# A change to a kernel

A Trainium2 kernel in Tile. Each change is traced through the code before it is run; then its result is given, and at the end why.

## The inputs

From the reference program:

~~~python
D_MODEL = 1024
BATCH = 1
SEQ = 256
DEPTH = 1
CTX_LEN = 256
GRID_W = 64
N_HEADS = 8
HEAD_DIM = 64
D_ATTN = N_HEADS * 2 * HEAD_DIM
D_HYENA = D_MODEL
SHORT_CONV = 3
FILTER_EMB = 33
FILTER_ORDER = 64
DECAY_TARGET = 1e-2
FAST_DECAY_PCT = 0.3
SLOW_DECAY_PCT = 1.5
D_FF = 2816
ROPE_THETA = 10000.0
Q_BLOCK = 128
N_MOD = 9
N_PROJ = 3 * D_HYENA + 3 * D_ATTN + 2 * D_MODEL
SPLITS = (3 * D_HYENA, 3 * D_HYENA + D_ATTN, 3 * D_HYENA + 2 * D_ATTN, 3 * D_HYENA + 3 * D_ATTN)
EPS = 1e-6
RWKV_HEAD = 64
RWKV_HEADS = 8
RWKV_DIM = RWKV_HEADS * RWKV_HEAD
W_LORA = 64
A_LORA = 64
G_LORA = 128
DECAY_SCALE = math.exp(-0.5)
LNX_EPS = 64e-5
ATT_HEADS = 8
ATT_KV_HEADS = 2
ATT_HEAD = 64
ATT_DIM = ATT_HEADS * ATT_HEAD
KV_DIM = ATT_KV_HEADS * ATT_HEAD
WINDOW = 128
BLOCK = 128
NEG_INF = -1e30
N_EXPERTS = 16
CAPACITY_FACTOR = 2
EXPERT_FF = 1024
NORM_EPS = 1e-6
RWKV_COLS = 3 * RWKV_DIM + G_LORA + 2 * W_LORA + 2 * A_LORA
_drawn_inputs = setup_inputs
def setup_inputs(seed=0):
    out = dict(first_inputs(seed))
    for name, value in second_inputs(seed + 1).items():
        if name != "x":
            out[name + "_2"] = value
    return out
def setup_inputs(seed=0):
    import zlib
    import numpy as np
    out = dict(_drawn_inputs(seed))
    spreads = {}
    factors = {'norm_g': 3.218,
     'hy_conv_b': 47.46,
     'filt_b1': 5.152,
     'filt_b2': 4.894,
     'filt_b3': 3.166,
     'filt_freq': 8.0,
     'lambda_q1': 5.025,
     'lambda_k1': 7.134,
     'subln_g': 92.349,
     'w_up_f_2': 3.54,
     'w_up_b_2': 3.886,
     'k_k_2': 200.0,
     'ln_x_b_2': 7.825,
     'attn_sink_2': 14.864,
     'a_up_f_2': 2.703,
     'a_up_b_2': 2.935,
     'k_a_2': 3.783,
     'ln_x_w_2': 2.955}
    for name, (base, spread) in spreads.items():
        noise = np.random.default_rng([zlib.crc32(name.encode()), seed]).standard_normal(out[name].shape)
        drawn = base * np.exp(spread * noise) if base else spread * noise
        out[name] = jnp.asarray(drawn.astype(out[name].dtype))
    for name, factor in factors.items():
        out[name] = (out[name] * factor).astype(out[name].dtype)
    return out
~~~

## The kernel

This version passes the check below. Parts that the changes do not touch are left out, as marked.

~~~python
import itertools
import math
from contextlib import ExitStack
import numpy as np
import concourse.bass as bass
import concourse.tile as tile
from concourse import mybir
F32 = mybir.dt.float32
F32R = mybir.dt.float32r
BF16 = mybir.dt.bfloat16
U32 = mybir.dt.uint32
I32 = mybir.dt.int32
AF = mybir.ActivationFunctionType
ALU = mybir.AluOpType
AX = mybir.AxisListType
PSUM = bass.MemoryType.PSUM
T = 256
D = 1024
KT = 8
# ... lines 20 to 22 left out
TWO_PI_HI = 6.28125
TWO_PI_LO = 2.0 * math.pi - 6.28125
ROUND = 12582912.0
DECAY = math.exp(-0.5)
RAW, RAW2 = 27, 14
DIAG = 2
EARLY = 2
WEAVE = 4, 2, 1
NORM = 3
SQJ = 1
START = 9
# ... lines 34 to 40 stand in the diff
_PV = [
    ("c", 8), ("c_ctx", 8), ("b_ada", 72), ("norm_g", 48), ("hy_conv_w", 72), ("hy_conv_b", 24),
    ("hy_bias", 8), ("subln_g", 1), ("norm_mix_g_2", 8), ("mu_prev_2", 15), ("mu_next_2", 15),
    ("a0_f_2", 4), ("a0_b_2", 4), ("k_k_2", 4), ("k_a_2", 4), ("r_k_2", 4), ("ln_x_w_2", 4), ("ln_x_b_2", 4),
    ("norm_ffn_g_2", 8),
]
_PVO = {}
_n = 0
for _name, _w in _PV:
    _PVO[_name] = _n
# ... lines 51 to 54 left out
        self.tiles = tiles
    def __getitem__(self, i):
        return self.tiles[i[1]][i[0], i[2]]
class Net:
    def __init__(self, tc, A, out):
        self.tc, self.nc, self.A, self.out = tc, tc.nc, A, out
        self.es = ExitStack()
        self.cst = self.pool("cst", 1, side="left")
        self.psum_pool("ps1", mm=3, at=3, aux=2)
# ... lines 64 to 66 left out
        self.ident = self.cst.tile([128, 128], F32, name="ident")
        nc.scalar.dma_start(out=self.ident, in_=A["ident"])
# ... lines 69 to 71 left out
        self.eps = self.cst.tile([128, 1], F32, name="eps")
        nc.vector.memset(self.eps, EPS)
    def pool(self, name, bufs, space=None, side=None, es=None):
# ... lines 75 to 80 left out
    def psum_pool(self, name, **banks):
        if hasattr(self, "psx"):
            self.psx.close()
        self.psx = ExitStack()
        self.banks = banks
        self.ps = self.pool(name, 1, space=PSUM, es=self.psx)
    def pt(self, tag, shape):
        return self.ps.tile(shape, F32, name=tag, tag=tag, bufs=self.banks[tag])
    def p(self, name, i=0, n=1):
        o = _PVO[name] + i
        return self.pv[:, o:o + n]
    def mm(self, shape):
        return self.pt("mm", shape)
    def at(self, shape):
        return self.pt("at", shape)
    def aux(self, shape):
        return self.pt("aux" if "aux" in self.banks else "a0", shape)
# ... lines 98 to 103 left out
    def weights(self, src, ring=False):
        nc = self.nc
        kt, cols = src.shape[1:]
        raw = self.raw_tile() if ring else self.wp.tile([128, kt, cols], F32, name="raw", tag="raw", bufs=self.n_raw)
        nc.sync.dma_start(out=raw, in_=src)
# ... lines 109 to 111 left out
        for k in range(0, kt, n):
            self.split(raw[:, k:k + n], hi[:, k:k + n], lo[:, k:k + n])
        return hi, lo
    def split(self, src, hi, lo, eng=None):
        self.high = self.nc.scalar.copy(out=hi, in_=src)
        self.low = (eng or self.nc.vector).tensor_tensor(out=lo, in0=src, in1=hi.bitcast(F32), op=ALU.subtract)
    def mm3(self, ps, w, x, first, last):
        nc = self.nc
        nc.tensor.matmul(out=ps, lhsT=w[0], rhs=x[0], start=first, stop=False)
        nc.tensor.matmul(out=ps, lhsT=w[0], rhs=x[1], start=False, stop=False)
        nc.tensor.matmul(out=ps, lhsT=w[1], rhs=x[0], start=False, stop=last)
    def gemm(self, *args, **kw):
        for _ in self.gemm_steps(*args, **kw):
            pass
    def gemm_steps(self, src, x, n, consume, c0=0, c1=None, steps=1, ring=False):
        i = 0
        for c in range(c0, src.shape[0] if c1 is None else c1):
            hi, lo = self.weights(src[c], ring)
            kt, w = src.shape[2:]
            for m in range(w // 128):
                ps = self.mm([128, n])
                s = slice(m * 128, m * 128 + 128)
# ... lines 134 to 141 left out
    def run(steps):
        for _ in steps:
            pass
    @staticmethod
    def weave(main, side, per=1):
        for _ in main:
            for _ in range(per):
                next(side, None)
    def square_sum(self, x, out, table=False):
        nc = self.nc
        junk = self.wk.tile([128, 512], BF16, name="sqj", tag="sqj", bufs=SQJ)
        nc.scalar.activation(out=junk[:, 0:x.shape[-1]], in_=x, func=AF.Square, accum_out=out)
        if table:
            nc.scalar.activation(out=self.junk, in_=junk[:, 0:1], func=AF.Sqrt)
    def rstd(self, parts):
        nc = self.nc
        r = self.wk.tile([128, 1], F32, name="rstd", tag="rstd", bufs=6)
        if parts.shape[-1] > 1:
            nc.vector.tensor_reduce(out=r, in_=parts, axis=AX.X, op=ALU.add)
            parts = r
        nc.scalar.activation(out=r, in_=parts, func=AF.Sqrt, scale=1.0 / D, bias=self.eps)
        nc.vector.reciprocal(out=r, in_=r)
        return r
    def stats(self, n=1):
        return [self.wk.tile([128, 4], F32, name="stat", tag="stat", bufs=18) for _ in range(n)]
    def diagonal(self, col, pool=None):
        d = (pool or self.wk).tile([128, 128], F32, name="diag", tag="diag", bufs=4 if pool else DIAG)
        self.dins = self.nc.vector.tensor_scalar(out=d, in0=self.ident, scalar1=col, scalar2=None, op0=ALU.mult).ins
        return d
    def row(self, a, pool, tag, blocks):
        nc = self.nc
        part = self.wk.tile([128, 2, 8], F32R, name="rparts", tag="rparts")
        nc.vector.tensor_copy(out=part[:, 0], in_=a)
        nc.vector.tensor_tensor(out=part[:, 1], in0=a, in1=part[:, 0].bitcast(F32), op=ALU.subtract)
        ps = self.aux([16, 128])
        nc.tensor.transpose(out=ps, in_=part.bitcast(F32).rearrange("p a j -> p (a j)"), identity=self.ident)
        out = []
        for n in range(2):
# ... lines 180 to 184 left out
            out.append(pool.tile([128, 512], F32, name="row", tag=tag, bufs=2))
            nc.scalar.copy(out=out[n], in_=po)
        return out
    def turned(self, ps, s, k, diag):
        for tt, d in enumerate(diag):
            self.nc.tensor.matmul(out=ps[:, tt * 128:tt * 128 + 128], lhsT=s[tt][:, k * 128:k * 128 + 128], rhs=d, start=True, stop=True)
    def ada_start(self):
        nc = self.nc
        self.sc = self.wk.tile([128, 8, 2], F32, name="sc")
        for v, nm in enumerate(("c", "c_ctx")):
            nc.scalar.activation(out=self.sc[:, :, v], in_=self.p(nm, 0, 8), func=AF.Silu)
# ... lines 196 to 201 left out
        nc.vector.tensor_tensor(out=self.blocks, in0=self.ident[0:16, 0:8], in1=self.ident[0:16, 8:16], op=ALU.add)
    def ada_raw(self, chunk, q, half, pool, bufs):
        raw = pool.tile([128, 4, 256], F32, name="araw", tag="araw", bufs=bufs)
        self.nc.sync.dma_start(out=raw, in_=self.A["w_ada"][chunk * 4 + q, :, half * 4:half * 4 + 4, :])
        return raw
    def ada_pe(self, chunk, q, pool):
        nc = self.nc
        ps = self.at([2, 256])
        for half in range(2):
            raw = self.ada_raw(chunk, q, half, pool, 10)
# ... lines 212 to 214 left out
        row = pool.tile([2, 256], F32, name="arow", tag="arow", bufs=2)
# ... lines 216 to 222 left out
    def ada_steps(self, items, pool, bufs=2):
        nc = self.nc
        late = []
        def finish(chunk, q, accs):
            for v, acc in enumerate(accs):
                ps = self.aux([128, 2])
                for m in range(2):
                    nc.tensor.matmul(out=ps[:, m:m + 1], lhsT=acc[:, m * 128:m * 128 + 128], rhs=self.ones[:, 0:1],
                                     start=True, stop=True)
                o = chunk * 8 + q * 2
                nc.vector.tensor_tensor(out=self.mods[:, o:o + 2, v], in0=ps, in1=self.p("b_ada", o, 2), op=ALU.add)
        for chunk, q, nv in items:
            accs = [pool.tile([128, 256], F32, name="acc", tag="acc", bufs=4) for _ in range(nv)]
            for half in range(2):
                raw = self.ada_raw(chunk, q, half, pool, bufs)
# ... lines 238 to 252 left out
        for v, nm in enumerate(("c", "c_ctx")):
            self.nc.sync.dma_start(out=self.scr[v], in_=self.A[nm][0:1].partition_broadcast(128))
            self.nc.scalar.activation(out=self.scr[v], in_=self.scr[v], func=AF.Silu)
    def ada_late(self, pool, rows):
# ... lines 257 to 260 left out
        for chunk in range(2, 9):
            nv = 2 if chunk < 5 else 1
            part = pool.tile([128, 2, 8, 2], F32, name="apart", tag="apart", bufs=2)
            for j in range(8):
                raw = pool.tile([128, D], F32, name="araw", tag="araw", bufs=2)
# ... lines 266 to 286 left out
    def postnorm(self, s, y, sums, squares, which=(0, 1)):
        nc = self.nc
        for tt in which:
# ... lines 290 to 296 left out
    def products(self, s, y, out):
        junk = self.wk.tile([128, 512], BF16, name="syj", tag="syj")
        self.nc.vector.scalar_tensor_tensor(out=junk[:, 0:y.shape[-1]], in0=y, scalar=2.0, in1=s, op0=ALU.mult, op1=ALU.mult,
                                            accum_out=out[:, 1])
# ... lines 301 to 310 left out
        nc.vector.reciprocal(out=new[:, 2:3], in_=new[:, 2:3])
# ... lines 312 to 319 left out
    def prenorm(self, s, v, g, shift, scale, h, squares=None):
# ... lines 321 to 335 left out
    def ffn_hidden(self, l, h, y, n, pl, side=iter(())):
# ... lines 337 to 339 left out
        for part, nt in enumerate(FF_PARTS):
            hid = [pl.tile([128, nt, n], F32R, name=f"hid{i}", tag=f"hid{i}") for i in "hl"]
            for j in range(0, nt, 2):
# ... lines 343 to 345 left out
                for i, w in enumerate((wg, wu)):
                    for m in range(2):
# ... lines 348 to 351 left out
                        if i == 0:
                            a.append(pl.tile([128, n], F32, name="act", tag="act", bufs=2))
# ... lines 354 to 362 left out
            for c in range(2):
                w = self.weights(self.A[f"w_ff_out{l}{part}"][c])
                for tt in range(n // 128):
                    if c == 0 and tt < 2:
                        if tt == 0:
                            first = [self.out_tile(hid, w, i, 0, nt - 1) for i in range(2)]
# ... lines 369 to 378 left out
    def out_tile(self, hid, w, tt, k0=0, k1=None, ps=None):
# ... lines 380 to 386 left out
    def ffn_last(self, w, hid, y, t0, row, sums, out, sy=None):
        nc = self.nc
        for tt in range(2):
# ... lines 390 to 398 left out
    def first_ffn(self):
# ... lines 400 to 412 left out
        part = lambda x, i: [q[:, :, cut[i]] for q in x]
# ... lines 414 to 420 left out
        with ExitStack() as es2:
# ... lines 422 to 437 left out
            for q in range(4):
# ... lines 439 to 456 left out
                for j in range(2):
                    k = 2 * q + j
                    for i in range(2):
                        t = self.wk.tile([128, T], F32, name="nt", tag="nt", bufs=3)
                        nc.scalar.activation(out=t, in_=y[:, k, cut[i]], func=AF.Identity, scale=a[:, j, i:i + 1],
                                             bias=self.mods[:, k, i:i + 1])
# ... lines 463 to 466 left out
        hid = self.ffn_hidden(0, h, yt, 2 * T, pl, side)
        for _ in side:
            pass
        ctx = []
        for tt in range(2):
            ctx.append(pl.tile([128, D], F32, name="ctx", tag="araw", bufs=2))
            nc.sync.dma_start(out=ctx[tt], in_=self.A["xc"][1, :, tt])
        def norms(i, sums):
            s = (self.xs, ctx)[i]
            sq = self.stats(2)
# ... lines 477 to 483 left out
        sums = self.stats(4)
# ... lines 485 to 487 left out
        row = self.post_row(pl, "act", "rblocks", 1, 1, 2, 0.5)
# ... lines 489 to 494 left out
        for _ in side:
            pass
        es.close()
    def filters(self, pl, pf, h3):
        dft = []
        for i in range(2):
            dft.append([pl.tile([128, 2, 128], F32R, name=f"dft{i}{q}") for q in "hl"])
# ... lines 502 to 545 left out
        ps = self.aux([128, 2])
# ... lines 547 to 552 left out
    def hyena_filter(self, pl, h3, n, dft):
        nc = self.nc
        C, S = dft[0], dft[1]
        c0 = n * 256
        part = lambda nm: [pl.tile([128, 2, 256], F32R, name=f"{nm}{i}", tag=f"{nm}{i}") for i in "hl"]
# ... lines 558 to 596 left out
        nc.vector.reciprocal(out=rn[:, j0:j0 + 2], in_=rn[:, j0:j0 + 2])
# ... lines 598 to 612 left out
    def hyena_conv(self, pl, n, dft, u, ypre):
        nc = self.nc
        C, S, CT, ST = dft
        K, rn = self.hy[n]
        part = lambda nm: [pl.tile([128, 2, 512], F32R, name=f"{nm}{i}", tag=f"{nm}{i}") for i in "hl"]
        ut = part("ut")
        for tt in range(2):
# ... lines 620 to 793 left out
    def second_ffn(self):
        self.weight_pool(4, 3)
        with ExitStack() as es:
# ... lines 797 to 801 left out
            hid = self.ffn_hidden(1, h, y, T, pl)
# ... lines 803 to 808 left out
            last = self.ffn_last(w, hid, y, 0, row, sums, out, sy)
# ... lines 810 to 813 left out
    def attend(self, pa, qq, kk, v, g, o):
# ... lines 815 to 817 left out
        for m in range(2):
# ... lines 819 to 846 left out
            sq = self.wk.tile([128, T], F32, name="sq", tag="nt", bufs=3)
# ... lines 848 to 852 left out
        nc.vector.reciprocal(out=r, in_=r)
# ... lines 854 to 863 left out
    def block2(self):
        nc = self.nc
        A = self.A
# ... lines 867 to 871 left out
        gates = ph.tile([128, 16, T], F32, name="gates")
# ... lines 873 to 922 left out
        self.raw = self.pool("moe_raw", 1, side="right", es=self.raw_es)
        self.count = itertools.count()
        pc = self.pool("route_const", 1, side="right", es=self.raw_es)
        for nm, shape in (("iota", [128, T + 4]), ("stack", [64, 256]), ("slotmask", [16, 128])):
# ... lines 927 to 931 left out
        nc.vector.tensor_tensor(out=wr, in0=wr, in1=self.p("norm_ffn_g_2", 0, 8).unsqueeze(2).broadcast_to([128, KT, 16]), op=ALU.mult)
        self.ss = pc.tile([128, 2, 4], F32, name="ss")
        with ExitStack() as es2:
# ... lines 935 to 949 left out
            def logits(c, tt):
# ... lines 951 to 956 left out
                sq = pr.tile([128, T], F32, name="sq2", tag="sq2", bufs=2)
# ... lines 958 to 982 left out
        for nm, shape in (("rc", [128, 6, 128]), ("r64", [128, 9, 64]), ("d8", [128, 8])):
# ... lines 984 to 1000 left out
        A = self.A
# ... lines 1002 to 1024 left out
    def rwkv_keys(self, ur):
        nc = self.nc
        kk = self.kkn
        for p in range(4):
            nc.vector.tensor_scalar(out=kk[:, p, :], in0=ur[:, 4 + p, :], scalar1=self.p("k_k_2", p), scalar2=None, op0=ALU.mult)
            sq = self.wk.tile([128, T], F32, name="sq", tag="nt", bufs=3)
# ... lines 1031 to 1049 left out
    def lanes(self, pl, ur, q, kv, fill):
        nc = self.nc
        slots = []
        for i in range(4):
            L = {"i": i}
            for nm in ("bb", "kh"):
                L[nm] = pl.tile([128, 4, 128], F32, name=f"{nm}{i}")
                nc.gpsimd.memset(L[nm], 0.0)
            for nm in ("ab", "ak", "hb", "hk", "bt", "kt"):
                L[nm] = pl.tile([128, 4, 64], F32, name=f"{nm}{i}")
            for nm, shape in (("W", [128, 2, T]), ("kr", [128, 2, T]), ("Wv", [128, T]), ("t0", [128, T]), ("t1", [128, T]),
                              ("cp", [128, 4, 8]), ("nt", [128, 4, 8]), ("sub", [128, 4, 8]),
                              ("sm", [128, 16])):
                L[nm] = pl.tile(shape, F32, name=f"{nm}s{i}")
# ... lines 1064 to 1100 left out
    def lane(self, L, p, d, ur):
# ... lines 1102 to 1109 left out
        last = 63 if d == 0 else 0
        ps = PS([128, 2, T])
        for tt in range(2):
# ... lines 1113 to 1132 left out
        for dst, src in ((bb, t0), (kh, t1)):
# ... lines 1134 to 1136 left out
        for src, strict, incl in ((bb, ab, hb), (kh, ak, hk)):
# ... lines 1138 to 1146 left out
        first, cs = (0, slice(0, 3)) if d == 0 else (1, slice(1, 4))
        for src, dst in ((bb, bt), (kh, kt)):
# ... lines 1149 to 1155 left out
        ps = PS([128, 2, 4, 64])
# ... lines 1157 to 1167 left out
        order = list(range(4)) if d == 0 else [3, 2, 1, 0]
        for n, c in enumerate(order):
            X = ak[:, c, :]
# ... lines 1171 to 1178 left out
            if n < 3:
                ps = PS([128, 64])
                self.mm_heads(ps, bt[:, c, :], U[:, c, :])
                nx = order[n + 1]
# ... lines 1183 to 1187 left out
        ps = PS([128, 4, 64])
        for n, c in enumerate(order):
# ... lines 1190 to 1198 left out
    def mm_heads(self, ps, w, x, start=True, stop=True):
        for r in HEADS:
            self.nc.tensor.matmul(out=ps[r], lhsT=w[r], rhs=x[r], start=start, stop=stop)
    def inverse(self, L, d):
        nc = self.nc
        PS = lambda: self.pt(f"a{L['i']}", [128, 4, 64])
# ... lines 1205 to 1215 left out
        nc.vector.tensor_reduce(out=cp, in_=P.rearrange("p u (b t) -> p u t b", b=8), axis=AX.X, op=ALU.add)
        X = L["t0"].rearrange("p (u s t) -> p u s t", u=4, s=8)
        nc.vector.tensor_tensor(out=X, in0=cp.unsqueeze(2).broadcast_to([128, 4, 8, 8]),
                                in1=self.d8.unsqueeze(1).unsqueeze(3).broadcast_to([128, 4, 8, 8]), op=ALU.mult)
        ps = self.pt(f"a{L['i']}", [128, 4, 8, 8])
        nc.tensor.matmul(out=ps, lhsT=self.rc[:, 5, :], rhs=X, start=True, stop=True)
# ... lines 1222 to 1224 left out
        for n in range(7):
            s = n if d == 0 else 7 - n
            r = slice(s + 1, 8) if d == 0 else slice(0, s)
# ... lines 1228 to 1235 left out
        ps = self.pt(f"a{L['i']}", [64, 4, 128])
        for j in range(4):
            nc.tensor.transpose(out=ps[:, j, :], in_=NT[:, j, :], identity=self.ident)
# ... lines 1239 to 1248 left out
    def rwkv_out(self, L, p, ur):
        nc = self.nc
        rc = self.rc
        PS = lambda shape: self.pt(f"a{L['i']}", shape)
# ... lines 1253 to 1255 left out
        nc.vector.tensor_reduce(out=mean, in_=y, axis=AX.X, op=ALU.add)
        nc.vector.tensor_scalar(out=mean, in0=mean, scalar1=1.0 / 64, scalar2=None, op0=ALU.mult)
        nc.vector.tensor_tensor(out=y, in0=y, in1=b4(mean), op=ALU.subtract)
        sq = L["t0"].rearrange("p (c t) -> p c t", c=4)
        nc.scalar.activation(out=sq, in_=y, func=AF.Square)
        nc.vector.tensor_reduce(out=var, in_=sq, axis=AX.X, op=ALU.add)
        nc.scalar.activation(out=var, in_=var, func=AF.Sqrt, scale=1.0 / 64, bias=self.eps_ln)
        nc.vector.reciprocal(out=var, in_=var)
        nc.vector.tensor_tensor(out=y, in0=y, in1=b4(var), op=ALU.mult)
        yield
        ps = PS([128, T])
        for c in range(4):
            for hh in range(2):
                r = slice(64 * hh, 64 * hh + 64)
                nc.tensor.matmul(out=ps[r, c * 64:c * 64 + 64], lhsT=y[r, c, :], rhs=self.ident[r, r], start=True, stop=True)
# ... lines 1271 to 1278 left out
        ps = PS([128, T])
# ... lines 1280 to 1282 left out
        ps = PS([128, T])
# ... lines 1284 to 1293 left out
    def banded_values(self, pl, kv, L):
        nc = self.nc
        ps = self.pt(f"a{L['i']}", [128, 2, 128])
        for tt in range(2):
            nc.tensor.transpose(out=ps[:, tt, :], in_=kv[:, 1, tt * 128:tt * 128 + 128], identity=self.ident)
        nc.scalar.copy(out=self.v2, in_=ps)
    def banded(self, L, j, q, kv):
        nc = self.nc
        PS = lambda shape: self.pt(f"a{L['i']}", shape)
        for g in range(2):
            hd = 4 * g + j
            r = slice(64 * g, 64 * g + 64)
# ... lines 1306 to 1311 left out
            nc.vector.tensor_reduce(out=st[:, 0:2], in_=s, axis=AX.X, op=ALU.max)
            nc.vector.tensor_scalar(out=st[:, 0:2], in0=st[:, 0:2], scalar1=sink, scalar2=-1.0, op0=ALU.max, op1=ALU.mult)
            nc.scalar.activation(out=st[:, 2:4], in_=st[:, 0:2], func=AF.Exp, bias=sink)
            for qt in range(2):
                nc.scalar.activation(out=s[:, qt, :], in_=s[:, qt, :], func=AF.Exp, bias=st[:, qt:qt + 1], accum_out=st[:, 4 + qt:5 + qt])
            yield
            nc.vector.tensor_tensor(out=st[:, 2:4], in0=st[:, 2:4], in1=st[:, 4:6], op=ALU.add)
            nc.vector.reciprocal(out=st[:, 2:4], in_=st[:, 2:4])
# ... lines 1320 to 1322 left out
            for qt in range(2):
                for kt in range(2):
                    nc.tensor.transpose(out=ps[:, kt, qt * 128:qt * 128 + 128], in_=s[:, qt, kt * 128:kt * 128 + 128], identity=self.ident)
# ... lines 1326 to 1329 left out
            for kt in range(2):
                nc.tensor.matmul(out=ps[r], lhsT=self.v2[:, kt, r], rhs=pT[:, kt, :], start=(kt == 0), stop=(kt == 1))
            nc.scalar.copy(out=q[r, j, :], in_=ps[r])
            yield
    def moe(self):
        nc = self.nc
        A = self.A
        es = ExitStack()
        pm = self.pool("moe", 1, es=es, side="right")
        x4 = self.x4
# ... lines 1340 to 1345 stand in the diff
            ss = pr.tile([128, 2, 2], F32, name="rr")
            nc.vector.tensor_reduce(out=ss[:, 0, :], in_=self.ss, axis=AX.X, op=ALU.add)
            nc.scalar.activation(out=ss[:, 1, :], in_=ss[:, 0, :], func=AF.Sqrt, scale=1.0 / D, bias=self.eps)
            nc.scalar.activation(out=self.junk, in_=ss[:, 1, 0:1], func=AF.Exp, scale=-1.0)
            nc.vector.reciprocal(out=ss[:, 0, :], in_=ss[:, 1, :])
            ss = ss[:, 0, :]
            st = pr.tile([128, 2, 2], F32, name="rst")
            for tt in range(2):
                nc.vector.tensor_reduce(out=st[:, 0, tt:tt + 1], in_=self.logits[tt], axis=AX.X, op=ALU.max, negate=True)
            nc.vector.tensor_tensor(out=st[:, 0, :], in0=st[:, 0, :], in1=ss, op=ALU.mult)
            aff = pr.tile([128, 2, E], F32, name="aff")
            for tt in range(2):
                nc.scalar.activation(out=aff[:, tt, :], in_=self.logits[tt], func=AF.Exp, scale=ss[:, tt:tt + 1],
# ... lines 1359 to 1365 stand in the diff
            at = pr.tile([16, T], F32, name="at")
            nc.vector.tensor_copy(out=at, in_=ps)
            top = pr.tile([16, 2, CAP], F32, name="top")
            val = top[:, 1, :]
            iu = pr.tile([16, CAP], U32, name="iu")
            sels = [pr.tile([16, E, 8], F32, name=f"sel{i}") for i in range(2)]
            d = pr.tile([128, 2, E, 8], F32, name="dist")
            tc = pr.tile([64, 16], F32, name="tc")
            h = [pm.tile([128, 2, 2, T], F32R, name=f"hm{p}", tag=f"h{p}") for p in range(4)]
            for tt in range(2):
                hf = pr.tile([128, D], F32, name="hf", tag=("P2", "hf")[tt])
                for p in range(4):
                    if p % 2 == 0:
                        s = slice(p * 256, p * 256 + 512)
                        with self.tc.issue_after(last.ins) if tt else ExitStack():
# ... lines 1381 to 1390 stand in the diff
                            self.tc.keep_in_program_order(nc.tensor.matmul(
                                out=rows[p][j][:, rds], lhsT=h[p][:, q, tt, j * 128:j * 128 + 128], rhs=P[:, tt, rds], start=(q + tt == 0),
                                stop=(q + tt == 2)))
            for rd in range(4):
                s = slice(rd * 8, rd * 8 + 8)
                nc.vector.max(out=val[:, s], in_=at)
                nc.vector.max_index(out=iu[:, s], in_max=val[:, s], in_values=at)
                if rd < 3:
                    nc.vector.match_replace(out=at, in_to_replace=val[:, s], in_values=at, imm_value=-1.0)
                nc.vector.tensor_copy(out=top[:, 0, s], in_=iu[:, s])
                sel = sels[rd % 2]
# ... lines 1402 to 1414 stand in the diff
                    nc.scalar.activation(out=P[:, :, rd], in_=d, func=AF.Relu, scale=-1.0, bias=self.ones[:, 0:1])
                else:
# ... lines 1417 to 1471 stand in the diff
            nc.scalar.activation(out=a, in_=g, func=AF.Silu)
            if e == E - 1:
                nc.scalar.activation(out=self.junk, in_=self.ones[:, 0:1], func=AF.Sqrt, bias=a[:, 0:1])
# ... lines 1475 to 1496 stand in the diff
            a = activate(e)
            next(ahead)
            hid = hidden(a)
# ... lines 1500 to 1535 stand in the diff
    def warm(self, pool):
        self.idle = pool.tile([128, 512], BF16, name="idle")
        self.nc.gpsimd.memset(self.idle, 1.0)
    def busy(self, n):
        ps = self.aux([128, 512])
        for _ in range(n):
            self.tc.keep_in_program_order(self.nc.tensor.matmul(out=ps, lhsT=self.idle[:, 0:128], rhs=self.idle, start=True, stop=True))
    def raw_tile(self):
        n = next(self.count) - RAW - 12
        pool, bufs = (self.raw, RAW) if n < 0 or n % (RAW + RAW2) >= RAW2 else (self.raw2, RAW2)
        return pool.tile([128, 4, 256], F32, name="raw", tag="raw", bufs=bufs)
def cols(v, n):
    return np.ascontiguousarray(v.reshape(n, 128).T)
def pack(w, cols):
    r, c = w.shape
    return w.reshape(r // 128, 128, c // cols, cols).transpose(2, 1, 0, 3)
def layout(inputs):
    I = {k: np.asarray(v) for k, v in inputs.items()}
    A = {}
    A["pv"] = np.concatenate([cols(I[nm], w) for nm, w in _PV], axis=1)
    A["ident"] = np.eye(128, dtype=np.float32)
    xc = np.concatenate([I["x"][0], I["ctx"][0]], axis=0)
    A["xc"] = xc.reshape(2, 2, 128, D).transpose(0, 2, 1, 3)
    for l in range(2):
        A[f"w_ff_in{l}"] = pack(I["w_ff_in"][0, l], 256)
        for part, nt in enumerate(FF_PARTS):
            a = 128 * sum(FF_PARTS[:part])
            A[f"w_ff_out{l}{part}"] = pack(I["w_ff_out"][0, l, a:a + 128 * nt], 512)
    A["w_ada"] = pack(I["w_ada"][0, :, 0:2 * D], 256)
    A["w_adat"] = I["w_ada"][0, :, 2 * D:].T.reshape(56, 128, D)
    A["c"], A["c_ctx"] = (I[nm].reshape(1, D) for nm in ("c", "c_ctx"))
    for nm in ("w_in", "w_hy_out", "w_da_out", "w_o"):
        A[nm] = pack(I[nm][0], 256)
    w1 = np.zeros((64, 64), np.float32)
    w1[:33] = I["filt_w1"][0]
    vec = [I[nm][0][:, None] for nm in ("filt_b1", "filt_b2", "filt_b3", "filt_freq", "lambda_q1", "lambda_k1",
                                       "lambda_q2", "lambda_k2")]
    pad = np.zeros((64, 8), np.float32)
    f = np.concatenate([w1, I["filt_w2"][0], I["filt_w3"][0], I["filt_w3"][0]] + vec + [pad], axis=1)
    A["fpk"] = np.concatenate([f, f], axis=0)
    A["filt_w4"] = np.concatenate([I["filt_w4"][0]] * 2, axis=0)
    t = np.linspace(0.0, 1.0, T).astype(np.float32)[:, None]
    om = np.float32(2.0 * math.pi) * np.arange(T, dtype=np.float32)[:, None] / np.float32(T)
    fr = np.linspace(1e-4, 15, 16).astype(np.float32)[None, :]
    z = np.concatenate([t, np.cos(fr * om), -np.sin(fr * om)], axis=1).T.astype(np.float32)
    A["zT"] = np.concatenate([z[:, 0::2], z[:, 1::2]], axis=1)
    A["delta"] = np.abs(np.linspace(math.log(1e-2) / 1.5, math.log(1e-2) / 0.3, D)).astype(np.float32)[None, :]
    A["tcol"] = -t[:, 0].reshape(128, 2)
    th = 2.0 * math.pi * (np.arange(T) + 0.5)[None, :] * np.arange(T)[:, None] / (2 * T)
    order = np.concatenate([np.arange(128), np.arange(255, 127, -1)])
    C, S = np.cos(th)[:, order], np.sin(th)[:, order]
    m = np.stack([C, S, C.T, S.T]).reshape(4, 2, 128, T).transpose(2, 0, 1, 3).astype(np.float32)
    half = np.stack([C, S])[:, :, 0:128].reshape(2, 128, 2, 128).transpose(1, 0, 2, 3).astype(np.float32)
    for nm, x in (("dft", m), ("dft_half", half)):
        high = (np.round(x * 1024) / 1024).astype(np.float32)
        A[nm] = np.stack([high, x - high])
    inv = 10000.0 ** (-np.arange(0, 32, 2) / 32.0)
    pos = np.stack([np.arange(T) // 64, np.arange(T) % 64])
    ang = np.stack([pos[a][None, :] * inv[:, None] for a in (0, 0, 1, 1)]).reshape(64, T)
    sgn = np.repeat(np.array([-1.0, 1.0, -1.0, 1.0]), 16)[:, None]
    cs = np.stack([np.cos(ang), np.sin(ang) * sgn])
    cs = np.concatenate([cs, cs], axis=1)
    A["rope"] = np.concatenate([cs * 0.125, cs]).transpose(1, 0, 2).astype(np.float32)
# ... lines 1599 to 1605 stand in the diff
    q = w[:, 1920:2432].reshape(D, 2, 4, 64).transpose(0, 2, 1, 3).reshape(D, 512)
    A["w2_fill"] = pack(np.concatenate([q, w[:, 2432:]], axis=1), 128)
    A["w_proj_rwkv_2"] = pack(I["w_proj_rwkv_2"][0], 256)
    A["w_proj_attn_2"] = pack(I["w_proj_attn_2"][0].reshape(2, 4, 64, D).transpose(1, 0, 2, 3).reshape(512, D), 256)
    A["w_out_2"] = pack(I["w_out_2"][0], 256).reshape(4, 128, 2, 4, 256).transpose(0, 2, 1, 3, 4).reshape(8, 128, 4, 256)
    A["w2c"] = np.stack([np.concatenate([I["w_up_f_2"][0], I["w_up_b_2"][0]]), np.concatenate([I["a_up_f_2"][0], I["a_up_b_2"][0]])],
                        axis=1)
    A["g_up_2"] = I["g_up_2"][0]
    A["w0"] = np.stack([I["w0_f_2"][0], I["w0_b_2"][0]])[None]
    i = np.arange(128)
# ... lines 1616 to 1619 left out
    one = lambda x: x.astype(np.float32)
    A["rc"] = np.stack([
        f32(blk(64)) * (one(s <= t) - one(s6 < 32)), f32(blk(64)) * (one(s < t) - one(s6 < 32)),
        f32(blk(64)) * (one(s >= t) - one(s6 >= 32)), f32(blk(64)) * (one(s > t) - one(s6 >= 32)),
        f32(blk(64)), f32(blk(8))], axis=1).astype(np.float32)
    t = t[:, :64]
    blk = lambda n: (s6 // n == t // n)
    A["r64"] = np.stack([
        f32(s6 < t), f32(s6 <= t), f32(s6 > t), f32(s6 >= t), f32(s6 == t), f32(blk(8)),
        *(one(s6 == t) - one(blk(2 * n) & ~blk(n)) for n in (8, 16, 32))], axis=1).astype(np.float32)
# ... lines 1630 to 1633 left out
    A["sink"] = I["attn_sink_2"]
    A["gfin"] = I["norm_final_g_2"][None]
    A["slotmask"] = np.repeat(np.eye(16), 8, axis=1).astype(np.float32)
    A["iota"] = np.concatenate([np.tile(np.arange(T), (128, 1)), i[:, None] + np.array([[0, 128]]), -i[:, None] - np.array([[0, 128]])], axis=1).astype(np.float32)
# ... lines 1638 to 1648 left out
def kernel(**inputs):
    import concourse.bacc as bacc
    from concourse.bass_utils import run_bass_kernel_spmd
    nc = bacc.Bacc("TRN2", target_bir_lowering=False, num_devices=1)
    arrays = {k: np.ascontiguousarray(v) for k, v in layout(inputs).items()}
    aps = {k: nc.dram_tensor(k, v.shape, mybir.dt.from_np(v.dtype), kind="ExternalInput").ap() for k, v in arrays.items()}
    out = nc.dram_tensor("out_0_dram", (1, T, D), F32, kind="ExternalOutput").ap()
# ... lines 1656 to 1659 left out
~~~

## The check

Each version is built for the chip and then run in the instruction-level simulator with its race detector on. The run must end, and the outputs must be finite and agree with the reference within bounds. A version can fail by a data race, a semaphore race, a deadlock, NaN or inf, wrong values, a read of memory that it has not written, or a refusal by the build. The simulator fills memory that was never written with NaN and refuses most reads of bytes that still belong to an earlier tile. Tile gives a tile its slot at its first write; tiles of one tag take their slots in the order in which the code first writes them, while other ready work may be reordered; a deadlock over slots is found when the kernel is built.

## Change 1, to the kernel above

~~~diff
--- before.py
+++ after.py
@@ -34,7 +34,7 @@
 SIDE = 1, 1, 3
 ADA, ADAN = ((1, 3), (0, 3)), (1, 2, 2, 0)
 CUT = 512
-WARM = 4, 4, 0, 8, 4
+WARM = 4, 8, 4
 FILL, FILL_RATE = 4, 0.31
 HEADS = (slice(0, 64), slice(64, 128))
 QUARTERS = tuple(slice(32 * i, 32 * i + 32) for i in range(4))
@@ -1340,6 +1340,24 @@
         E, CAP = 16, 32
         col = pm.tile([128, 2, E], F32, name="col")
         self.raw2 = self.pool("moe_raw2", 1, es=es, side="left")
+        def load(src):
+            raw = self.raw_tile()
+            nc.sync.dma_start(out=raw, in_=src)
+            return raw
+        def product(src, x, ps, first=0):
+            for k in range(KT):
+                raw = load(src[first + k])
+                for j, q in enumerate(QUARTERS):
+                    nc.tensor.matmul(out=ps[q], lhsT=x(k), rhs=raw[:, j, :], start=(k == 0), stop=(k == KT - 1))
+                if k % 2:
+                    yield
+        gates = {}
+        def gate_up(e):
+            gates[e] = [self.mm([128, 256])]
+            x = lambda k: xg[k // 2][:, k % 2, e, :]
+            yield from product(A["exp_w_gate_2"], x, gates[e][0], e * KT)
+            gates[e].append(self.pt("a0", [128, 256]))
+            yield from product(A["exp_w_up_2"], x, gates[e][1], e * KT)
         with ExitStack() as es2:
             pr = self.pool("route", 1, es=es2, side="right")
             self.warm(pr)
@@ -1359,7 +1377,7 @@
                                      bias=st[:, 0, tt:tt + 1], accum_out=st[:, 1, tt:tt + 1])
             nc.vector.reciprocal(out=st[:, 1, :], in_=st[:, 1, :])
             last = nc.vector.tensor_tensor(out=aff, in0=aff, in1=st[:, 1, :].unsqueeze(2).broadcast_to([128, 2, E]), op=ALU.mult)
-            self.busy(WARM[4])
+            self.busy(WARM[2])
             ps = self.mm([16, T])
             for tt in range(2):
                 self.tc.keep_in_program_order(nc.tensor.transpose(out=ps[:, tt * 128:tt * 128 + 128], in_=aff[:, tt, :], identity=self.ident))
@@ -1381,10 +1399,8 @@
                             nc.vector.tensor_scalar(out=hf[:, s], in0=x4[:, tt, s], scalar1=ss[:, tt:tt + 1], scalar2=None, op0=ALU.mult)
                     self.split(hf[:, p * 256:p * 256 + 256], h[p][:, 0, tt], h[p][:, 1, tt], nc.gpsimd)
             P = pr.tile([128, 2, 4, E, 8], F32R, name="P2", tag="P2")
-            rows = {}
+            rows = [[self.pt(tag, [128, 4, E, 8]) for _ in range(2)] for tag in ("mm", "a0", "a1")]
             def gather(p, rds):
-                if p not in rows:
-                    rows[p] = [self.pt(tag, [128, 4, E, 8]) for tag in (("mm", "mm"), ("a0", "a0"), ("a1", "a1"), ("a2", "a3"))[p]]
                 for j in range(2):
                     for q in range(2):
                         for tt in range(2):
@@ -1402,13 +1418,14 @@
                 nc.vector.tensor_tensor(out=sel, in0=top[:, 0, s].unsqueeze(1).broadcast_to([16, E, 8]),
                                         in1=self.slotmask.rearrange("p (e s) -> p e s", e=E), op=ALU.mult)
                 if rd == 0:
-                    self.busy(WARM[3])
+                    self.busy(WARM[1])
                 ps = self.pt(("a2", "a3")[rd % 2], [128, E, 8])
                 self.tc.keep_in_program_order(nc.tensor.matmul(out=ps, lhsT=self.ones[0:16, :], rhs=sel, start=True, stop=True))
-                if rd < 3:
-                    self.busy(WARM[rd])
-                if rd == 2:
-                    gather(0, slice(0, 2))
+                if rd == 0:
+                    self.busy(WARM[0])
+                else:
+                    for p in range(3):
+                        gather(p, slice(rd - 1, rd))
                 if rd < 3:
                     for tt in range(2):
                         nc.scalar.activation(out=d[:, tt], in_=ps, func=AF.Abs, bias=self.iota[:, T + 2 + tt:T + 3 + tt])
@@ -1417,55 +1434,38 @@
                     for tt in range(2):
                         nc.vector.tensor_scalar(out=P[:, tt, rd], in0=ps, scalar1=self.iota[:, T + tt:T + tt + 1], scalar2=None,
                                                 op0=ALU.is_equal)
-            for p in (1, 2):
-                gather(p, slice(0, 2))
             xg = []
-            for p in range(4):
-                gather(p, slice(2 if p < 3 else 0, 4))
-                ps = rows[p]
+            def gathered(p):
                 xg.append(pm.tile([128, 2, E, CAP], F32, name=f"xg{p}", tag=f"h{p}"))
                 x = xg[p].rearrange("p j e (r s) -> p j r e s", r=4)
-                nc.scalar.activation(out=x[:, 0], in_=ps[0], func=AF.Copy, scale=self.p("norm_ffn_g_2", 2 * p))
-                nc.vector.tensor_scalar(out=x[:, 1], in0=ps[1], scalar1=self.p("norm_ffn_g_2", 2 * p + 1), scalar2=None, op0=ALU.mult)
-            ps = self.pt("a2", [64, 16])
+                nc.scalar.activation(out=x[:, 0], in_=rows[p][0], func=AF.Copy, scale=self.p("norm_ffn_g_2", 2 * p))
+                nc.vector.tensor_scalar(out=x[:, 1], in0=rows[p][1], scalar1=self.p("norm_ffn_g_2", 2 * p + 1), scalar2=None, op0=ALU.mult)
+            for p in range(3):
+                gather(p, slice(3, 4))
+                gathered(p)
+            rows.append([self.pt(tag, [128, 4, E, 8]) for tag in ("a2", "a3")])
+            ahead = gate_up(0)
+            next(ahead)
+            gather(3, slice(0, 4))
+            gathered(3)
+            next(ahead)
+            next(ahead)
+            ps = self.pt("a0", [64, 16])
             nc.tensor.transpose(out=ps, in_=top.rearrange("p a s -> p (a s)"), identity=self.ident[0:16, 0:16])
             nc.vector.tensor_copy(out=tc, in_=ps)
-            ps = self.pt("a3", [128, 2, 16])
+            ps = self.pt("a0", [128, 2, 16])
             for i in range(2):
                 nc.tensor.matmul(out=ps[:, i, :], lhsT=self.stack[:, 128 * i:128 * i + 128], rhs=tc, start=True, stop=True)
             nc.vector.tensor_copy(out=col, in_=ps)
-        self.psum_pool("psm", eps=3, pt=1, acc0=1, acc1=1, acc2=1, acc3=1)
         pe = self.pool("experts", 1, es=es, side="left")
-        acc = [self.pt(f"acc{j}", [128, 2, 256]) for j in range(4)]
-        for j in range(4):
-            for tt in range(2):
-                nc.tensor.matmul(out=acc[j][:, tt], lhsT=self.ident, rhs=x4[:, tt, j * 256:j * 256 + 256], start=(tt == 0), stop=False)
         gfin = pe.tile([128, D], F32, name="gfin")
-        sq = pe.tile([128, 256], F32, name="sq")
+        sq, sq2 = [pe.tile([128, 256], BF16, name=nm) for nm in ("sq", "sq2")]
         nc.gpsimd.dma_start(out=gfin, in_=A["gfin"][0:1].partition_broadcast(128))
-        def load(src):
-            raw = self.raw_tile()
-            nc.sync.dma_start(out=raw, in_=src)
-            return raw
-        def product(src, x, ps, first=0):
-            for k in range(KT):
-                raw = load(src[first + k])
-                for j, q in enumerate(QUARTERS):
-                    nc.tensor.matmul(out=ps[q], lhsT=x(k), rhs=raw[:, j, :], start=(k == 0), stop=(k == KT - 1))
-                if k % 2:
-                    yield
         def slots(e):
             sc = pe.tile([128, T], F32, name="scat", tag="scat", bufs=2)
             nc.vector.tensor_scalar(out=sc, in0=self.iota[:, 0:T], scalar1=col[:, 0, e:e + 1], scalar2=col[:, 1, e:e + 1],
                                     op0=ALU.is_equal, op1=ALU.mult)
             return sc
-        gates = {}
-        def gate_up(e):
-            gates[e] = [self.pt("eps", [128, 256])]
-            x = lambda k: xg[k // 2][:, k % 2, e, :]
-            yield from product(A["exp_w_gate_2"], x, gates[e][0], e * KT)
-            gates[e].append(self.pt("eps", [128, 256]))
-            yield from product(A["exp_w_up_2"], x, gates[e][1], e * KT)
         def activate(e):
             g, u = gates.pop(e)
             a = pe.tile([128, 256], F32, name="ea", tag="ea", bufs=2)
@@ -1475,22 +1475,25 @@
             nc.vector.tensor_tensor(out=a, in0=a, in1=u, op=ALU.mult)
             return a
         def hidden(a):
-            ps = self.pt("pt", [128, 2, 128])
+            ps = self.pt("a0", [128, 2, 128])
             for h in range(2):
                 nc.tensor.transpose(out=ps[:, h], in_=a[:, h * 128:h * 128 + 128], identity=self.ident)
             hid = pe.tile([128, 2, 128], F32, name="ehid", tag="ehid", bufs=2)
             nc.vector.tensor_copy(out=hid, in_=ps)
             return lambda k: hid[:, k % 2, k // 2 * 32:k // 2 * 32 + 32]
+        banks = [self.pt(tag, [128, 2, 256]) for tag in ("a1", "a1", "a2", "a3")]
+        acc = lambda tt, j: banks[j][:, tt]
+        order = [(tt, j) for tt in range(2) for j in range(4)]
         def scatter(e, ys):
             sc = slots(e)
-            for tt in range(2):
-                for j, q in enumerate(QUARTERS):
-                    nc.tensor.matmul(out=acc[j][:, tt], lhsT=sc[q, tt * 128:tt * 128 + 128], rhs=ys[q], start=False, stop=False)
+            for tt, j in order:
+                q = QUARTERS[j]
+                nc.tensor.matmul(out=acc(tt, j), lhsT=sc[q, tt * 128:tt * 128 + 128], rhs=ys[q], start=False, stop=False)
         def copy_out(ps):
-            ys = pe.tile([128, 256], F32, name="ys", tag="ys", bufs=2)
+            ys = pe.tile([128, 256], F32, name="ys", tag="ys", bufs=2)[:, 0:ps.shape[-1]]
             nc.scalar.copy(out=ys, in_=ps)
             return ys
-        self.run(gate_up(0))
+        self.run(ahead)
         late = None
         for e in range(E - 1):
             ahead = gate_up(e + 1)
@@ -1500,36 +1503,71 @@
             next(ahead)
             if late:
                 scatter(*late)
-            ps = self.pt("eps", [128, 256])
+            else:
+                for i, (tt, j) in enumerate(order):
+                    nc.tensor.matmul(out=acc(tt, j), lhsT=self.ident, rhs=x4[:, tt, j * 256:j * 256 + 256], start=(i < 4), stop=False)
+            ps = self.mm([128, 256])
             self.run(product(A["exp_w_down_2"], hid, ps, e * KT))
             late = e, copy_out(ps)
             self.run(ahead)
         hid = hidden(activate(E - 1))
         scatter(*late)
         sc = slots(E - 1)
-        for j in range(4):
-            ps = self.pt("eps", [128, 256])
-            for half in range(2):
-                raw = load(A["exp_down_last"][2 * j + half])
-                for i, q in enumerate(QUARTERS):
-                    nc.tensor.matmul(out=ps[q], lhsT=hid(4 * half + i), rhs=raw[:, i, :], start=(half == 0), stop=(half == 1))
-            ys = copy_out(ps)
+        ss = self.ss
+        def columns(n):
+            if n < 3:
+                ps = self.mm([128, 256])
+                for half in range(2):
+                    raw = load(A["exp_down_last"][2 * n + half])
+                    for i, q in enumerate(QUARTERS):
+                        self.tc.keep_in_program_order(nc.tensor.matmul(out=ps[q], lhsT=hid(4 * half + i), rhs=raw[:, i, :],
+                                                                       start=(half == 0), stop=(half == 1)))
+            else:
+                ps = self.mm([128, 128])
+                raw = load(A["exp_down_last"][3 + n]).rearrange("p a b -> p (a b)").rearrange("p (k c) -> p k c", k=KT)
+                for k in range(KT):
+                    self.tc.keep_in_program_order(nc.tensor.matmul(out=ps[QUARTERS[k % 4]], lhsT=hid(k), rhs=raw[:, k, :],
+                                                                   start=(k < 4), stop=(k >= 4)))
+            return copy_out(ps)
+        def finish(n, ys):
+            j = min(n, 3)
+            c = slice(0, 256) if n < 3 else slice(128 * (n - 3), 128 * (n - 3) + 128)
+            part = [acc(tt, j) for tt in range(2)]
+            for tt in range(2):
+                self.tc.keep_in_program_order(nc.tensor.matmul(out=part[tt][:, c], lhsT=sc[:, tt * 128:tt * 128 + 128], rhs=ys, start=False,
+                                                               stop=(tt == 1 and n != 3)))
+            if n == 3:
+                return
             s = slice(j * 256, j * 256 + 256)
-            for tt in range(2):
-                nc.tensor.matmul(out=acc[j][:, tt], lhsT=sc[:, tt * 128:tt * 128 + 128], rhs=ys, start=False, stop=(tt == 1))
-            for tt in range(2):
-                nc.scalar.activation(out=sq, in_=acc[j][:, tt], func=AF.Square, accum_out=self.ss[:, tt, j:j + 1])
-                nc.vector.tensor_tensor(out=x4[:, tt, s], in0=acc[j][:, tt], in1=gfin[:, s], op=ALU.mult)
-        r = pe.tile([128, 2], F32, name="fr")
-        nc.vector.tensor_reduce(out=r, in_=self.ss, axis=AX.X, op=ALU.add)
-        nc.scalar.activation(out=r, in_=r, func=AF.Sqrt, scale=1.0 / D, bias=self.eps)
-        nc.vector.reciprocal(out=r, in_=r)
+            x = [x4[:, tt, s] for tt in range(2)]
+            nc.scalar.activation(out=sq, in_=part[0], func=AF.Square, accum_out=ss[:, 0, j:j + 1])
+            nc.vector.tensor_copy(out=x[1], in_=part[1])
+            nc.vector.scalar_tensor_tensor(out=sq2, in0=x[1], scalar=1.0, in1=x[1], op0=ALU.mult, op1=ALU.mult, accum_out=ss[:, 1, j:j + 1])
+            if n == 4:
+                r = pe.tile([128, 2], F32, name="fr")
+                nc.vector.tensor_reduce(out=r, in_=ss, axis=AX.X, op=ALU.add)
+                nc.scalar.activation(out=r, in_=r, func=AF.Sqrt, scale=1.0 / D, bias=self.eps)
+            nc.vector.tensor_tensor(out=x[0], in0=part[0], in1=gfin[:, s], op=ALU.mult)
+            nc.vector.tensor_tensor(out=x[1], in0=x[1], in1=gfin[:, s], op=ALU.mult)
+            if n == 4:
+                nc.vector.reciprocal(out=r, in_=r)
+                return r
+        ys = columns(0)
+        for n in range(1, 5):
+            ahead = columns(n)
+            finish(n - 1, ys)
+            ys = ahead
+        r = finish(4, ys)
         for s in (slice(0, 512), slice(512, 1024)):
             x = x4[:, 0, s]
             nc.vector.tensor_scalar(out=x, in0=x, scalar1=r[:, 0:1], scalar2=None, op0=ALU.mult)
             nc.sync.dma_start(out=self.out[0, 0:128, s], in_=x)
             x = x4[:, 1, s]
-            nc.scalar.activation(out=x, in_=x, func=AF.Copy, scale=r[:, 1:2])
+            if s.start == 0:
+                nc.scalar.activation(out=x, in_=x, func=AF.Copy, scale=r[:, 1:2])
+            else:
+                nc.scalar.activation(out=x[:, 0:256], in_=x[:, 0:256], func=AF.Copy, scale=r[:, 1:2])
+                nc.vector.tensor_scalar(out=x[:, 256:512], in0=x[:, 256:512], scalar1=r[:, 1:2], scalar2=None, op0=ALU.mult)
             nc.scalar.dma_start(out=self.out[0, 128:256, s], in_=x)
         es.close()
         self.raw_es.close()
@@ -1599,7 +1637,10 @@
     A["w_router_2"] = I["w_router_2"][0]
     for nm in ("exp_w_gate_2", "exp_w_up_2", "exp_w_down_2"):
         A[nm] = I[nm][0].reshape(16 * KT, 128, 4, 256)
-    A["exp_down_last"] = A["exp_w_down_2"][15 * KT:].reshape(2, 4, 128, 4, 256).transpose(3, 0, 2, 1, 4).reshape(8, 128, 4, 256)
+    last = I["exp_w_down_2"][0, 15].reshape(KT, 128, D)
+    A["exp_down_last"] = np.concatenate([
+        last[:, :, 0:768].reshape(2, 4, 128, 3, 256).transpose(3, 0, 2, 1, 4).reshape(6, 128, 4, 256),
+        last[:, :, 768:].reshape(KT, 128, 2, 128).transpose(2, 1, 0, 3).reshape(2, 128, 4, 256)])
     w = I["w_in_2"][0]
     A["w2_lora"] = pack(w[:, 1536:1920], 128)
     A["w2_rkv"] = pack(w[:, 0:1536], 128)
~~~

### Trace

1. The diff, hunk by hunk.
 - `WARM` goes from five entries to three.
 - `load`, `product` and `gate_up` move ahead of routing, with gate in tag `mm` and up in `a0` instead of `eps`.
 - `rows` is made up front for p=0..2 on `mm`, `a0`, `a1`. `gather` runs one round at a time.
 - `gathered(p)` fills xg[p]. Gate work for expert 0 is interleaved with p=3 on `a2`/`a3`.
 - `psm` is gone. Accumulators become `banks` on a1, a1, a2, a3, and `sq`/`sq2` become BF16.
 - Accumulators are seeded with x4 in the e=0 trip.
 - The last expert's down product goes by `columns`/`finish`, five pieces, n=0..4.
 - The final scaling is split by engine, and `exp_down_last` is repacked.

2. WARM. `self.busy(WARM[2])` is 4, `WARM[1]` is 8 and `WARM[0]` is 4, which are the old WARM[4], [3] and [0]. The removed entries served rounds 1 and 2, where gather now runs. Every printed index is in range.

3. Bank counts. Does the old pool have enough slots for the new uses? The definition of this pool is left out. The old code held rows[0] in two `mm`, rows[1] in two `a0`, rows[2] in two `a1` and rows[3] in `a2` and `a3`, each 4*16*8*4 = 2048 bytes, one bank. That needs mm, a0, a1 at two and a2, a3 at one: eight, all there are. So `aux` is not a tag here, and `busy` uses `a0`.

4. Gather by rounds. At rd=1 `gather(p, slice(0, 1))` reads P round 0, written at the end of trip 0. At rd=2 it reads round 1, at rd=3 round 2, and after the loop `slice(3, 4)` reads round 3. Each round of p=0..2 is covered once, and p=3 takes `slice(0, 4)`. Does `start` of a later round spoil an earlier one in the same bank? The Trainium skill's PSUM page says `first_mm` clears bits over the whole bank but not data. For each j the four matmuls (q+tt = 0,1,1,2) finish their group before the next round's start, and `keep_in_program_order` pins them. Finished columns keep their data.

5. Reuse of h by xg. xg[p] shares tag h{p} with h[p], bufs 1. `gathered(p)` comes after the last `gather(p, ...)`, so its first write waits for those readers. Sizes agree: 2*2*256 and 2*16*32 floats, 4096 bytes each. P and hf keep their shared tag as before.

6. Slots during routing. `a2` holds rd 0 and 2, `a3` rd 1 and 3, each read into `d` or P before rows[3] is first written. The `mm` transpose is copied to `at` before rows[0]. The gate tile of expert 0 is first written after `gathered(0)`, which frees an `mm` slot. The three `next(ahead)` calls run k=0,1, then 2,3, then 4,5, reading xg[0], xg[1], xg[2], all filled. `self.run(ahead)` then does k=6,7 on xg[3], filled by `gathered(3)`, and the up product in `a0`. The two small `a0` tiles for `tc` and `col` follow the release of rows[1]. No cycle appears.

7. Slots in the expert loop. For e=0: gate(0) in one `mm`, gate(1) starts in the other, and down(0) takes gate(0)'s after `activate(0)`. For e=7: gate(8) takes the slot of down(6), already read by `copy_out`. `a0` alternates up(e), hidden(e), up(e+1); up(e) is released by activate before up(e+1) needs a slot. At e=14 gate(15) and up(15) are complete before `activate(15)`. Two slots suffice each time.

8. Accumulator seed. For `i < 4`, tt=0 with j=0..3 has start=True, one per bank. For tt=1 start is False: does that add old rows data? The start cleared the whole bank's bits on all four quadrants, so columns 256..511 are overwritten, as the skill's has_written rule says. The four banks were released by `gathered(2)` and `gathered(3)`. Scatter begins in trip e=1, after the seed, and covers e=0..13; `scatter(*late)` after the loop does 14. In scatter, bank j always uses row tile j, so two different row tiles never share a bank there.

9. Repacked last weights. Six rows: reshape(2,4,128,3,256) transposed to (n, half, 128, i, 256), so index 2n+half matches `load(...[2 * n + half])` with k = 4*half+i. Two rows: (2,128,8,128) flattened per partition to k*128+c, matching the `(k c)` view at index 3+n = 6 and 7. In n=3,4, quadrant k%4 starts at k<4 and adds at k+4. Eight loads as before, so the `raw_tile` count stays aligned.

10. Finish order. `columns(1)` precedes `finish(0)`; ys bufs is 2, and ys2 takes ys0's slot after finish(0), which is pinned before columns(2). `mm` likewise needs only two. n=3 writes columns 0..127 of both tt and returns; n=4 writes 128..255, and then the whole part is read. Is reading tt=0 before its own `stop` a fault? The skill says `last_mm` has no effect on hardware, and the bank's last matmul, tt=1, carries stop. All of ss columns 0..3 are written (j=0,1,2 and 3 at n=4) before the reduce.

11. Engines and memory. ScalarE reads part[0] while VectorE copies part[1], in one bank: a collision? Both are one tile, and Tile serializes same-bank pairs of two engines within a tensor. `scalar_tensor_tensor` has both inputs in SBUF on the same partitions. BF16 goes only to the discarded output; accum_out is F32. Space: sq and sq2 take 512 bytes each, together the old sq's 1024; ys, fr and gfin are unchanged.

12. Tail. x4[:, 1, 512:1024] is scaled in 256-column halves by ScalarE and VectorE, both before its DMA through tracked dependencies.

13. Forecast: no fault follows from the printed lines. The riskiest new access is the seed with start only on tt=0, closed by `start=(i < 4)` clearing each whole bank before tt=1 lands. The residual doubt is the unprinted pool definition, which the old uses fix at 2,2,2,1,1.

Verdict before the run: it passes the check (chance of passing: 87 in 100).

### Result

The version passed the check.

## Why change 1 passed

A near version failed with a data race:

~~~text
PsumBankConflict: PSUM bank conflict (core 0): PE WRITE(a1_14943) and the earlier PE WRITE(a1_14943) both use PSUM bank 2, partitions 0-31, and nothing orders them: the earlier instruction is PE instruction #8824 and engine PE is only synchronized with PE instructions through #8803. PSUM collision: two Tensor Engine matmuls from different row tiles (stationary operands at SBUF partitions 64 and 0, tiling mode 32x128) write the same PSUM bank quadrant (partitions 0-127 and 0-127) without ordering. The PE array runs different row tiles of one tiling mode concurrently; on trn2 this is NRT error 1004 (PSUM_COLLISION) at 4 or more fp32 columns per matmul and silently wrong sums at 1-2 columns.
[cut]
~~~

From that version to this one (the hunks that bear on the fault; 2 others are left out):

~~~diff
--- before.py
+++ after.py
@@ -1483,6 +1483,6 @@
             return lambda k: hid[:, k % 2, k // 2 * 32:k // 2 * 32 + 32]
         banks = [self.pt(tag, [128, 2, 256]) for tag in ("a1", "a1", "a2", "a3")]
-        acc = lambda tt, j: banks[tt + j % 2 * 2][:, j // 2]
-        order = [(j // 2, j) for j in range(4)] + [(1 - j // 2, j) for j in range(4)]
+        acc = lambda tt, j: banks[j][:, tt]
+        order = [(tt, j) for tt in range(2) for j in range(4)]
         def scatter(e, ys):
             sc = slots(e)
~~~

The easiest place to break is `scatter`. Its stationary operand is `sc[q, ...]`, a 32-partition slice, so each j is its own row tile.

In this version `acc = lambda tt, j: banks[j][:, tt]` gives each bank one j. Both tt writes to a bank come from the same row tile, and queue order then suffices. The seed and `finish` use all 128 rows, so they bring no second 32-row tile.

The near version had `banks[tt + j % 2 * 2][:, j // 2]`. That puts j=0 and j=2 (operands at partitions 0 and 64) in one bank, and j=1 and j=3 in another. `banks[0]` and `banks[1]` both carry tag `a1`. The message names `a1`, partitions 64 and 0, and mode 32x128, which fits j=2 against j=0. Which of the two `a1` tiles it was is not printed; either fits. The `order` list there put the two writes of one scatter to `banks[0]` six matmuls apart and those to `banks[1]` two apart, and did not synchronise them.

The rule, in the message and the Trainium skill's PSUM page, is that different row tiles of one tiling mode may not write one bank quadrant together, and queue order does not separate them. The kernel before the change also had one bank per j, through `acc[j][:, tt]`.

On a chip. No chip run of this version is shown, and a pass in the simulator leaves that open.

The trace in hindsight. The forecast was right. Step 8 decided it: bank j takes only row tile j in `scatter`. Step 13 ranks the seed's start flags as riskiest, while the near version's run shows the row-tile layout was the sharper risk; step 8 had already closed that one.

Step 7's "gate(8) takes the slot of down(6)" is a guess. Both the slot of gate(7) and that of down(6) have been read by then, and the printed code does not say which is chosen. The conclusion of two `mm` slots holds.

Step 3 rests on the left-out definition of the routing pool, inferred from old uses as 2+2+2+1+1=8. The clean run settles that the slots suffice.

To carry over. When accumulators are regrouped over PSUM banks, list for each bank quadrant the start partition of every stationary operand that writes it; 32-row matmuls of one tiling mode from different row tiles must not share a bank quadrant without a wait or an explicit drain.
